# Splitting of the second weight unit into high and low parts moved to GpSimd, with the matching handoff to TensorE in the opening phase

A Trainium2 kernel in raw Bass, reviewed for correctness before it was run.

## The reference

~~~python
import math
import jax, jax.numpy as jnp
from jax import lax
import numpy as np
D_MODEL = 1024
BATCH = 1
SEQ = 512
DEPTH = 1
DEC_BATCH = 8
DEC_SEQ = 4
PAST_LEN = 256
PAGE_SIZE = 128
HEAD_DIM = 64
H_A = 6
H_B = 6
C_GROUPS = 4
C_GROUP_DIM = 64
W_A = H_A * HEAD_DIM
W_B = H_B * HEAD_DIM
W_C = C_GROUPS * C_GROUP_DIM
MIX_WIDTH = W_A + W_B + W_C
IN_WIDTH = 3 * W_A + 3 * W_B + 2 * W_C
MOBA_BLOCK = 256
MOBA_TOPK = 3
MOBA_QBLOCK = 64
SB_QBLOCK = 128
CHUNK = 128
D_FF = 4 * D_MODEL
DEEPNORM_ALPHA = (2 * DEPTH) ** 0.25
DEEPNORM_BETA = (8 * DEPTH) ** -0.25
LN_EPS = 1e-5
kernel_name = 'hymba_moba_stickbreak_gmlp_deepnorm_step'
def layer_norm(x, g, b):
    xf = x.astype(jnp.float32)
    mu = xf.mean(-1, keepdims=True)
    var = jnp.square(xf - mu).mean(-1, keepdims=True)
    return ((xf - mu) * lax.rsqrt(var + LN_EPS) * g + b).astype(x.dtype)
def alibi_slopes(n):
    def pow2(m):
        start = 2.0 ** (-8.0 / m)
        return [start ** (i + 1) for i in range(m)]
    p = 2 ** int(math.floor(math.log2(n)))
    s = pow2(p)
    if p < n:
        s = s + pow2(2 * p)[0::2][: n - p]
    return jnp.asarray(np.array(s, dtype=np.float32))
def moba_attention(q, k, v, q_pos, slopes, q_block):
    Bn, H, Q, D = q.shape
    L = k.shape[2]
    n_blk = -(-L // MOBA_BLOCK)
    pad = n_blk * MOBA_BLOCK - L
    k = jnp.pad(k, ((0, 0), (0, 0), (0, pad), (0, 0)))
    v = jnp.pad(v, ((0, 0), (0, 0), (0, pad), (0, 0)))
    kb = k.reshape(Bn, H, n_blk, MOBA_BLOCK, D)
    vb = v.reshape(Bn, H, n_blk, MOBA_BLOCK, D)
    k_mean = kb.astype(jnp.float32).mean(3)
    k_sel = min(MOBA_TOPK, n_blk)
    scale = HEAD_DIM ** -0.5
    blk_ids = jnp.arange(n_blk)
    offs = jnp.arange(MOBA_BLOCK)
    bi = jnp.arange(Bn)[:, None, None]
    hi = jnp.arange(H)[None, :, None]
    def attend(args):
        qc, pc = args
        qb = pc.shape[0]
        cur = pc // MOBA_BLOCK
        gate = jnp.einsum('bhqd,bhnd->bhqn', qc.astype(jnp.float32), k_mean)
        gate = jnp.where(blk_ids[None, :] < cur[:, None], gate, -jnp.inf)
        _, top = lax.top_k(gate, k_sel)
        sel_ok = top < cur[:, None]
        cur_b = jnp.broadcast_to(cur[:, None], (Bn, H, qb, 1))
        blocks = jnp.concatenate([top, cur_b], -1)
        ok = jnp.concatenate([sel_ok, jnp.ones(cur_b.shape, bool)], -1)
        ns = blocks.shape[-1]
        flat = blocks.reshape(Bn, H, qb * ns)
        kg = kb[bi, hi, flat].reshape(Bn, H, qb, ns, MOBA_BLOCK, D)
        vg = vb[bi, hi, flat].reshape(Bn, H, qb, ns, MOBA_BLOCK, D)
        kpos = blocks[..., None] * MOBA_BLOCK + offs
        s = jnp.einsum('bhqd,bhqnsd->bhqns', qc, kg).astype(jnp.float32) * scale
        dist = (pc[:, None, None] - kpos).astype(jnp.float32)
        s = s - slopes[:, None, None, None] * dist
        mask = ok[..., None] & (kpos <= pc[:, None, None])
        s = jnp.where(mask, s, -jnp.inf)
        p = jax.nn.softmax(s.reshape(Bn, H, qb, ns * MOBA_BLOCK), axis=-1)
        p = p.reshape(Bn, H, qb, ns, MOBA_BLOCK).astype(v.dtype)
        return jnp.einsum('bhqns,bhqnsd->bhqd', p, vg)
    nq = Q // q_block
    qs = q.reshape(Bn, H, nq, q_block, D).transpose(2, 0, 1, 3, 4)
    ps = q_pos.reshape(nq, q_block)
    out = lax.map(attend, (qs, ps))
    return out.transpose(1, 2, 0, 3, 4).reshape(Bn, H, Q, D)
def stick_breaking_attention(q, k, v, q_pos, q_block):
    Bn, H, Q, D = q.shape
    L = k.shape[2]
    kpos = jnp.arange(L)
    scale = HEAD_DIM ** -0.5
    def attend(args):
        qc, pc = args
        z = jnp.einsum('bhqd,bhld->bhql', qc, k).astype(jnp.float32) * scale
        before = kpos[None, :] < pc[:, None]
        log_keep = jnp.where(before, jax.nn.log_sigmoid(-z), 0.0)
        after = lax.cumsum(log_keep, axis=3, reverse=True) - log_keep
        a = jnp.where(before, jnp.exp(jax.nn.log_sigmoid(z) + after), 0.0)
        return jnp.einsum('bhql,bhld->bhqd', a.astype(v.dtype), v)
    nq = Q // q_block
    qs = q.reshape(Bn, H, nq, q_block, D).transpose(2, 0, 1, 3, 4)
    ps = q_pos.reshape(nq, q_block)
    out = lax.map(attend, (qs, ps))
    return out.transpose(1, 2, 0, 3, 4).reshape(Bn, H, Q, D)
def chunk_spatial_gating(u, v, w_s, b_s):
    Bn, T, G, gd = v.shape
    n = min(T, CHUNK)
    w = jnp.tril(w_s[:, :n, :n])
    vc = v.reshape(Bn, T // n, n, G, gd)
    mix = jnp.einsum('gts,bcsgd->bctgd', w, vc) + jnp.transpose(b_s[:, :n])[:, :, None]
    return u * mix.reshape(Bn, T, G, gd)
def gather_pages(cache_l, page_table):
    g = cache_l[page_table]
    return g.reshape(g.shape[0], g.shape[1] * g.shape[2], g.shape[3], g.shape[4])
def hybrid_layer(h, past, q_pos, moba_qb, sb_qb, slopes, w_in, w_out, w_s, b_s,
                 lnc_g, lnc_b, ln1_g, ln1_b, w_ff1, w_ff2, ln2_g, ln2_b):
    Bn, T, _ = h.shape
    z = h @ w_in
    sizes = (W_A, W_A, W_A, W_B, W_B, W_B, W_C, W_C)
    splits = [sum(sizes[: i + 1]) for i in range(len(sizes) - 1)]
    qa, ka, va, qb, kb, vb, uc, vc = jnp.split(z, splits, axis=-1)
    qa = qa.reshape(Bn, T, H_A, HEAD_DIM)
    ka = ka.reshape(Bn, T, H_A, HEAD_DIM)
    va = va.reshape(Bn, T, H_A, HEAD_DIM)
    qb = qb.reshape(Bn, T, H_B, HEAD_DIM)
    kb = kb.reshape(Bn, T, H_B, HEAD_DIM)
    vb = vb.reshape(Bn, T, H_B, HEAD_DIM)
    if past is None:
        fka, fva, fkb, fvb = ka, va, kb, vb
    else:
        pka, pva, pkb, pvb = past
        fka = jnp.concatenate([pka, ka], axis=1)
        fva = jnp.concatenate([pva, va], axis=1)
        fkb = jnp.concatenate([pkb, kb], axis=1)
        fvb = jnp.concatenate([pvb, vb], axis=1)
    bhld = lambda t: t.transpose(0, 2, 1, 3)
    o_a = moba_attention(bhld(qa), bhld(fka), bhld(fva), q_pos, slopes, moba_qb)
    o_b = stick_breaking_attention(bhld(qb), bhld(fkb), bhld(fvb), q_pos, sb_qb)
    uc = jax.nn.gelu(uc).reshape(Bn, T, C_GROUPS, C_GROUP_DIM)
    vc = layer_norm(jax.nn.gelu(vc).reshape(Bn, T, C_GROUPS, C_GROUP_DIM), lnc_g, lnc_b)
    o_c = chunk_spatial_gating(uc, vc, w_s, b_s)
    mixed = jnp.concatenate([
        o_a.transpose(0, 2, 1, 3).reshape(Bn, T, W_A),
        o_b.transpose(0, 2, 1, 3).reshape(Bn, T, W_B),
        o_c.reshape(Bn, T, W_C)], axis=-1)
    h = layer_norm(DEEPNORM_ALPHA * h + mixed @ w_out, ln1_g, ln1_b)
    f = jnp.square(jax.nn.relu(h @ w_ff1)) @ w_ff2
    h = layer_norm(DEEPNORM_ALPHA * h + f, ln2_g, ln2_b)
    return h, (ka, va, kb, vb, vc.reshape(Bn, T, W_C))
def setup_inputs(seed: int = 0) -> dict:
    key = jax.random.key(seed)
    ks = jax.random.split(key, 24)
    n_pages = PAST_LEN // PAGE_SIZE
    n_used = DEC_BATCH * n_pages
    n_pool = n_used + n_used // 4
    f32 = jnp.float32
    nrm = lambda k, shape, s: jax.random.normal(k, shape, f32) * s
    cshape = (DEPTH, n_pool, PAGE_SIZE, H_A, HEAD_DIM)
    cshape_b = (DEPTH, n_pool, PAGE_SIZE, H_B, HEAD_DIM)
    page_table = jax.random.permutation(ks[6], n_pool)[:n_used].astype(jnp.int32).reshape(DEC_BATCH, n_pages)
    w_in = nrm(ks[7], (DEPTH, D_MODEL, IN_WIDTH), D_MODEL ** -0.5)
    col = jnp.arange(IN_WIDTH)
    is_value = ((col >= 2 * W_A) & (col < 3 * W_A)) | ((col >= 3 * W_A + 2 * W_B) & (col < 3 * W_A + 3 * W_B))
    w_in = w_in * jnp.where(is_value, DEEPNORM_BETA, 1.0).astype(f32)
    return {
        'x_prompt': nrm(ks[0], (BATCH, SEQ, D_MODEL), 1.0),
        'x_sample': nrm(ks[1], (DEC_BATCH, DEC_SEQ, D_MODEL), 1.0),
        'cache_k_a': nrm(ks[2], cshape, 1.0),
        'cache_v_a': nrm(ks[3], cshape, 1.0),
        'cache_k_b': nrm(ks[4], cshape_b, 1.0),
        'cache_v_b': nrm(ks[5], cshape_b, 1.0),
        'page_table': page_table,
        'ln_in_g': 1.0 + nrm(ks[8], (D_MODEL,), 0.02),
        'ln_in_b': nrm(ks[9], (D_MODEL,), 0.02),
        'w_in': w_in,
        'w_out': nrm(ks[10], (DEPTH, MIX_WIDTH, D_MODEL), MIX_WIDTH ** -0.5 * DEEPNORM_BETA),
        'w_spatial': nrm(ks[11], (DEPTH, C_GROUPS, CHUNK, CHUNK), CHUNK ** -0.5),
        'b_spatial': 1.0 + nrm(ks[12], (DEPTH, C_GROUPS, CHUNK), 0.1),
        'ln_c_g': 1.0 + nrm(ks[13], (DEPTH, C_GROUPS, C_GROUP_DIM), 0.02),
        'ln_c_b': nrm(ks[14], (DEPTH, C_GROUPS, C_GROUP_DIM), 0.02),
        'ln1_g': 1.0 + nrm(ks[15], (DEPTH, D_MODEL), 0.02),
        'ln1_b': nrm(ks[16], (DEPTH, D_MODEL), 0.02),
        'w_ff1': nrm(ks[17], (DEPTH, D_MODEL, D_FF), D_MODEL ** -0.5 * DEEPNORM_BETA),
        'w_ff2': nrm(ks[18], (DEPTH, D_FF, D_MODEL), D_FF ** -0.5 * DEEPNORM_BETA),
        'ln2_g': 1.0 + nrm(ks[19], (DEPTH, D_MODEL), 0.02),
        'ln2_b': nrm(ks[20], (DEPTH, D_MODEL), 0.02),
    }
def reference(x_prompt, x_sample, cache_k_a, cache_v_a, cache_k_b, cache_v_b, page_table,
              ln_in_g, ln_in_b, w_in, w_out, w_spatial, b_spatial, ln_c_g, ln_c_b,
              ln1_g, ln1_b, w_ff1, w_ff2, ln2_g, ln2_b):
    slopes = alibi_slopes(H_A)
    hp = layer_norm(x_prompt, ln_in_g, ln_in_b)
    hs = layer_norm(x_sample, ln_in_g, ln_in_b)
    pos_p = jnp.arange(SEQ, dtype=jnp.int32)
    pos_s = PAST_LEN + jnp.arange(DEC_SEQ, dtype=jnp.int32)
    st_p = []
    st_s = []
    for l in range(DEPTH):
        params = (w_in[l], w_out[l], w_spatial[l], b_spatial[l], ln_c_g[l], ln_c_b[l],
                  ln1_g[l], ln1_b[l], w_ff1[l], w_ff2[l], ln2_g[l], ln2_b[l])
        hp, sp = hybrid_layer(hp, None, pos_p, min(MOBA_QBLOCK, SEQ), min(SB_QBLOCK, SEQ), slopes, *params)
        past = (gather_pages(cache_k_a[l], page_table), gather_pages(cache_v_a[l], page_table),
                gather_pages(cache_k_b[l], page_table), gather_pages(cache_v_b[l], page_table))
        hs, ss = hybrid_layer(hs, past, pos_s, 1, DEC_SEQ, slopes, *params)
        st_p.append(sp)
        st_s.append(ss)
    k_a_prompt = jnp.stack([s[0] for s in st_p])
    v_a_prompt = jnp.stack([s[1] for s in st_p])
    k_b_prompt = jnp.stack([s[2] for s in st_p])
    v_b_prompt = jnp.stack([s[3] for s in st_p])
    k_a_sample = jnp.stack([s[0] for s in st_s])
    v_a_sample = jnp.stack([s[1] for s in st_s])
    k_b_sample = jnp.stack([s[2] for s in st_s])
    v_b_sample = jnp.stack([s[3] for s in st_s])
    v_c_sample = jnp.stack([s[4] for s in st_s])
    return (hp, hs, k_a_prompt, v_a_prompt, k_b_prompt, v_b_prompt,
            k_a_sample, v_a_sample, k_b_sample, v_b_sample, v_c_sample)
_drawn_inputs = setup_inputs
def setup_inputs(seed=0):
    import zlib
    import numpy as np
    out = dict(_drawn_inputs(seed))
    spreads = {}
    factors = {'b_spatial': 2.86,
     'ln_c_b': 2.917,
     'ln1_g': 7.824,
     'ln1_b': 7.8,
     'ln2_g': 8.055,
     'ln2_b': 8.361}
    for name, (base, spread) in spreads.items():
        noise = np.random.default_rng([zlib.crc32(name.encode()), seed]).standard_normal(out[name].shape)
        drawn = base * np.exp(spread * noise) if base else spread * noise
        out[name] = __import__('jax').numpy.asarray(drawn.astype(out[name].dtype))
    for name, factor in factors.items():
        out[name] = (out[name] * factor).astype(out[name].dtype)
    return out
~~~

## The kernel before

This version passed the check below.

Parts that the change does not touch are left out, as marked.

~~~python
from contextlib import ExitStack
import numpy as np
from concourse import mybir
ALU = mybir.AluOpType
ACT = mybir.ActivationFunctionType
AX_X = mybir.AxisListType.X
F32 = mybir.dt.float32
F32R = mybir.dt.float32r
I32 = mybir.dt.int32
P = 128
D_MODEL = 1024
KT = D_MODEL // P
SEQ = 512
NB = 8
NQ = 4
NS = NB * NQ
T = SEQ + NS
QT = SEQ // P
CUT = NS + 2 * P
WIDE = (T - CUT, CUT)
SAMPLES, PROMPT = slice(0, NS), slice(NS, T)
HD = 64
H = 6
PAIRS = H // 2
W_ATT = H * HD
GROUPS = 4
W_C = GROUPS * HD
PAST = 256
PAGE = 128
PAGES = PAST // PAGE
CHUNK = 128
D_FF = 4 * D_MODEL
SCALE = HD ** -0.5
ALPHA = 2 ** 0.25
EPS = 1e-5
MOBA_BLOCK = 256
MOBA_TOPK = 3
assert max(SEQ, PAST + NQ) <= 2 * MOBA_BLOCK and MOBA_TOPK >= 2
SLOPES = [0.25, 0.0625, 0.015625, 0.00390625, 0.5, 0.125]
NEG = -1e30
SK = PAST + NS
IN_UNITS = 22
OUT_UNITS = D_MODEL // P
FG = 4
NG = D_FF // (P * FG)
FF_UNITS = 2 * NG * FG
UNITS = IN_UNITS + OUT_UNITS + FF_UNITS
STAGE = 2
RING = 4
ITEMS = 2 * PAIRS * QT * 2
K_RING = 8
K_EARLY = 2
K_SLOT = (*range(8), 2, 3, 4, 5, 6, 7, 2, 3)
V_IN_KEYS = {(1, 2): 0, (1, 3): 1, (3, 0): 0, (3, 1): 1, (3, 2): 4, (3, 3): 5}
DVE_CENTRES = 4
X_ORDER = (QT, *range(QT))
C_TILE = (2, 3, 0, 1)
Y_ORDER = (0, 1, QT, 2, 3)
# ... lines 59 to 66 left out
CONST, CONSTS = _pack(("ident", P), ("below_neg", P), ("upto", P), ("mean", P))
S_CONST, S_CONSTS = _pack(("s_bias", 2 * SK), ("s_neg", 2 * SK), ("s_head", W_ATT),
                          ("s_pick", 16), ("s_chunk", NS))
S_ROWS = 4 * SK
def hybrid_layer(nc, x_prompt, x_sample, weights, cache_k_a, cache_v_a, cache_k_b, cache_v_b,
# ... lines 72 to 84 left out
    with ExitStack() as ctx:
        def sb(name, shape, dt=F32, to=None):
            return (to or ctx).enter_context(nc.sbuf_tensor(name, shape, dt))
        def sem(name):
            return ctx.enter_context(nc.semaphore(name))
# ... lines 90 to 93 left out
        m_lo = sb("m_lo", [P, KT, T], F32R)
        w_raw = sb("w_raw", [P, STAGE, KT * P])
        w_hi = sb("w_hi", [P, RING, KT * P], F32R)
        w_lo = sb("w_lo", [P, RING, KT * P], F32R)
        lnp = sb("lnp", [P, 4, KT])
        eps = sb("eps", [P, 1])
# ... lines 100 to 178 left out
        wo_hi = sb("wo_hi", [P, OUT_UNITS - RING, KT * P], F32R, to=wo)
        wo_lo = sb("wo_lo", [P, OUT_UNITS - RING, KT * P], F32R, to=wo)
        wo.close()
        ln2 = sb("ln2", [P, 2, D_MODEL], to=ff)
        gb = sb("gb", [2, D_MODEL], to=ff)
        y_pair = sb("y_pair", [P, 2], to=ff)
        y_rows = sb("y_rows", [2, P], to=ff)
        y_n = sb("y_n", [P, QT + 1, D_MODEL], to=ff)
        y_st = sb("y_st", [P, QT + 1, 12], to=ff)
        y_mv = sb("y_mv", [P, QT + 1, 2], to=ff)
        y_sd = sb("y_sd", [P, QT + 1], to=ff)
        y_rs = sb("y_rs", [P, QT + 1], to=ff)
        y_sh = sb("y_sh", [P, QT + 1], to=ff)
        ff.close()
        acc = ctx.enter_context(nc.psum_tensor("acc", [P, 4, 512], F32))
        s_bank = [ctx.enter_context(nc.psum_tensor(f"s_bank{j}", [P, 512], F32)) for j in range(2)]
        t_bank = ctx.enter_context(nc.psum_tensor("t_bank", [P, 512], F32))
        o_bank = ctx.enter_context(nc.psum_tensor("o_bank", [P, 512], F32))
        def c_(name, r=P, lo=0, hi=None):
            where, t = (CONST, cst) if name in CONST else (S_CONST, s_cst)
            at, n = where[name]
            if t is s_cst and at < S_ROWS:
                t = s_rows
            elif t is s_cst:
                at -= S_ROWS
            return t[0:r, at + lo:at + (n if hi is None else hi)]
        def ident(r):
            return c_("ident", r, 0, r)
        x_loaded = [sem(f"x_loaded{j}") for j in range(QT + 1)]
        const_loaded, const2_loaded, s_const_loaded = sem("const_loaded"), sem("const2_loaded"), sem("s_const_loaded")
        pages_loaded = sem("pages_loaded")
        x_stat = sem("x_stat")
        x_std = sem("x_std")
        x_factors = sem("x_factors")
        x_norm = sem("x_norm")
        xt_ready = sem("xt_ready")
        xn_dve, xn_act = sem("xn_dve"), sem("xn_act")
        x_hi, x_lo = sem("x_hi"), sem("x_lo")
        w0_hi, w0_lo = sem("w0_hi"), sem("w0_lo")
        zeroed, eps1_set = sem("zeroed"), sem("eps1_set")
        bias_ready, sb_ready = sem("bias_ready"), sem("sb_ready")
        w_loaded = [sem(f"w_loaded{j}") for j in range(STAGE)]
        hi_done, lo_done = sem("hi_done"), sem("lo_done")
        half_done = sem("half_done")
        acc_act, acc_dve = sem("acc_act"), sem("acc_dve")
        z_copied, q_copied = sem("z_copied"), sem("q_copied")
        q_stack_hi, q_stack_lo = sem("q_stack_hi"), sem("q_stack_lo")
        k_stack_hi, k_stack_lo = sem("k_stack_hi"), sem("k_stack_lo")
        kv_turned = sem("kv_turned")
        kv_act = sem("kv_act")
        kv_new_ready = sem("kv_new_ready")
        kv_out = [sem(f"kv_out{j}") for j in range(2)]
        s_ready = sem("s_ready")
        row_maxed, max_ready = sem("row_maxed"), sem("max_ready")
        p_written = sem("p_written")
        rsum_inverted = sem("rsum_inverted")
        stick_left = sem("stick_left")
        p_scaled = sem("p_scaled")
        pt_ready, pt_read = sem("pt_ready"), sem("pt_read")
        o_ready = sem("o_ready")
        mhi_ready, m_ready = sem("mhi_ready"), sem("m_ready")
        gelu_done = sem("gelu_done")
        vt_ready, vt_read = sem("vt_ready"), sem("vt_read")
        vt_zero, wbd_zero = sem("vt_zero"), sem("wbd_zero")
        v_steps, v_sq = sem("v_steps"), sem("v_sq")
        g_loaded, wbd_loaded, wsp_ready = sem("g_loaded"), sem("wbd_loaded"), sem("wsp_ready")
        wsp_loaded = sem("wsp_loaded")
        mix_ready = sem("mix_ready")
        mix_steps = sem("mix_steps")
        mix_hi, mix_lo = sem("mix_hi"), sem("mix_lo")
        kp_loaded = [sem(f"kp_loaded{j}") for j in range(K_RING)]
        vp_loaded = [sem(f"vp_loaded{j}") for j in range(8)]
        s_scores_done = sem("s_scores_done")
        s_maxed, s_max_negated = sem("s_maxed"), sem("s_max_negated")
        s_probs_written = sem("s_probs_written")
        s_stick_left = sem("s_stick_left")
        s_scaled = sem("s_scaled")
# ... lines 256 to 296 left out
        OWN = (slice(0, HD), slice(HD, P))
        Q_PARTS = (slice(0, 2 * P), slice(2 * P, SEQ))
# ... lines 299 to 309 left out
        TURNS = [(0, 0), (0, 1), (1, 0), (1, 1), (2, 0), (2, 1), (3, 0), (4, 0), (3, 1), (4, 1)]
# ... lines 311 to 317 left out
        def values_of(gi, b4, pg):
            if (gi, b4) in V_IN_KEYS:
                return keys_of(V_IN_KEYS[gi, b4])[:, pg].rearrange("p c k -> p (c k)")
            if gi == 1:
                return w_raw[:, b4, W_ATT * pg:W_ATT * (pg + 1)]
            return v_pg[:, b4 - 1, pg, :] if b4 else v_pg0[:, pg, :]
        def values_sem(gi, b4):
# ... lines 325 to 328 left out
        MLP_HEAD = [("up", 0), ("up", 1), ("down", 0)]
        MLP_BODY = [("up", 2), ("down", 1), ("up", 3), ("down", 2)]
        MLP_ROUNDS = (NG - 2) // 2
        MLP_TAIL = [("last", NG - 1)]
        UPS, DOWNS = FG, KT
# ... lines 334 to 338 left out
        OUT_ORDER = [(0, m) for m in range(RING)] + [(1, 0)] + [(0, m) for m in range(RING, KT)] \
            + [(1, m) for m in range(1, KT)]
        ACT0, DVE0 = act_reads(FF0), dve_reads(FF0)
        DVE_END = DVE0 + NG * (UPS + 2 * DOWNS)
# ... lines 343 to 357 left out
        def _(sp):
# ... lines 359 to 365 left out
            def load_unit(u, slot, count):
                if count is not None:
                    sp.wait_ge(lo_done, count)
                sp.dma_start(w_raw[:, slot, :], weights[u]).then_inc(w_loaded[slot], 16)
            def load_first(u):
                load_unit(u, u % STAGE, u - STAGE + 1 if u >= STAGE else None)
# ... lines 372 to 431 left out
            for g in range(GROUPS):
                j, g2 = divmod(g, 2)
                sp.dma_start(bsp[HD * g2:HD * (g2 + 1), j, :],
                             b_spatial[g:g + 1, :].to_broadcast([HD, CHUNK])).then_inc(g_loaded, 16)
            sp.wait_ge(lo_done, IN_UNITS + RING)
            load_values(1, 0)
            load_values(1, 1)
# ... lines 439 to 460 left out
                sp.dma_start(ln2[:, j, :], row.to_broadcast([P, D_MODEL])).then_inc(ln2_loaded, 16)
            def store(o, j, done, count):
                t = Y_ORDER[o]
                dst = y_prompt[0, P * t:P * (t + 1), :] if t < QT else y_sample.rearrange("b t d -> (b t) d")
                sp.wait_ge(done, count)
                sp.dma_start(dst[:, 512 * j:512 * (j + 1)],
                             y_n[0:rows[t], o, 512 * j:512 * (j + 1)]).then_inc(y_written, 16)
            for n in range(5):
                store(n // 2, (1, 0)[n % 2], y_pool_done, n + 1)
            store(3, 0, y_act_done, 1)
            store(4, 0, y_dve_done, 1)
            store(3, 1, y_act_done, 2)
            store(2, 0, y_pool_done, 6)
            store(4, 1, y_dve_done, 2)
            sp.wait_ge(y_written, 16 * 2 * (QT + 1))
            for j in range(2):
                sp.wait_ge(kv_out[j], 16 * 6)
            sp.wait_ge(samples_written, 16 * 5)
        @block.gpsimd
        def _(pool):
            def lo_part(slot, stage, u):
                pool.wait_ge(hi_done, u)
                for a in range(0, KT * P, 2 * P):
                    part = slice(a, a + 2 * P)
                    op = pool.tensor_tensor(w_lo[:, slot, part], w_raw[:, stage, part],
                                            w_hi[:, slot, part].bitcast(F32), ALU.subtract)
                op.then_inc(lo_done, 1)
            pool.memset(eps[:, :], EPS).then_inc(zeroed, 1)
            pool.memset(eps1[:, :], EPS / ALPHA ** 2).then_inc(eps1_set, 1)
            for y in range(2):
                pool.memset(qbd[y][:, :, :, :], 0.0).then_inc(zeroed, 1)
            pool.wait_ge(w_loaded[0], 16)
            pool.tensor_copy(w_hi[:, 0, :], w_raw[:, 0, :]).then_inc(w0_hi, 1)
            pool.wait_ge(w0_hi, 1)
            for a in range(4):
                part = slice(2 * P * a, 2 * P * (a + 1))
                pool.tensor_tensor(w_lo[:, 0, part], w_raw[:, 0, part], w_hi[:, 0, part].bitcast(F32),
                                   ALU.subtract).then_inc(w0_lo if a < 3 else lo_done, 1)
            lo_part(1, 1, 1)
            lo_part(2, 2 % STAGE, 2)
            lo_part(3, 3 % STAGE, 3)
            def keep_samples(i):
                y, p = divmod(i, PAIRS)
                if i == 0:
                    pool.wait_ge(zeroed, 3)
                pool.wait_ge(acc_act, 3 * i + 3)
                pool.wait_ge(acc_dve, 3 * i + 3)
                for h in range(2):
                    r = slice(HD * h, HD * (h + 1))
                    pool.tensor_copy(qbd[y][r, :, p, 8 * p + NQ * h:8 * p + NQ * (h + 1)],
                                     z_q[i % 2][r, SAMPLES].rearrange("d (b q) -> d b q", q=NQ)).then_inc(q_copied, 1)
                    pool.wait_ge(q_copied, 2 * i + h + 1)
                pool.tensor_copy(k_new[y][:, p, :], z_kv[i % 2][:, 0, SAMPLES]).then_inc(z_copied, 1)
            for u in range(4, IN_UNITS + RING):
                lo_part(u % RING, u % STAGE, u)
                if u in (10, 12):
                    pool.wait_ge(s_const_loaded, 32)
                    a = 2 * ((u - 10) // 2)
                    src = c_("s_bias" if a == 0 else "s_neg")
                    pool.tensor_copy(sb_r[:, a:a + 2, :], src.rearrange("p (g k) -> p g k", k=SK)).then_inc(sb_ready, 1)
                if u >= 7 and (u - 7) % 3 == 0 and (u - 7) // 3 < 6:
                    pool.wait_ge(lo_done, u + 1)
                    keep_samples((u - 7) // 3)
            pool.wait_ge(wbd_zero, 1)
            for b in range(NB):
                pool.dma_start(wbd[NQ * b:NQ * (b + 1), :, NQ * b:NQ * (b + 1)],
                               w_spatial[0:NQ, :, 0:NQ]).then_inc(wbd_loaded, 16)
            pool.wait_ge(wsp_loaded, 16)
            for g in range(GROUPS):
                pool.tensor_tensor(wsp[:, g, :], wsp[:, g, :], c_("upto"), ALU.mult).then_inc(wsp_ready, 1)
            pool.wait_ge(wbd_loaded, 16 * NB)
            for g in range(GROUPS):
                pool.tensor_tensor(wbd[:, g, :], wbd[:, g, :], c_("s_chunk", NS), ALU.mult).then_inc(wsp_ready, 1)
            for u in range(IN_UNITS + RING, FF0):
                pool.wait_ge(hi_done, u)
                pool.tensor_tensor(wo_lo[:, u - IN_UNITS - RING, :], w_raw[:, u % STAGE, :],
                                   wo_hi[:, u - IN_UNITS - RING, :].bitcast(F32), ALU.subtract).then_inc(lo_done, 1)
            for u in range(FF0, FF0 + RING):
                lo_part(u % RING, u % STAGE, u)
            pool.wait_ge(mean_copied, 2)
            for k in range(DVE_CENTRES, KT):
                pool.tensor_tensor(res[:, k, halves(1)], res[:, k, halves(1)], mean_b[:, halves(1)],
                                   ALU.subtract).then_inc(centred_pool, 1)
            def segment(kind, par, prev, c):
                if prev is None:
                    return
                for j in range(FG):
                    lo_part((FF0 + j) % RING, (FF0 + j) % STAGE, c["unit"] + j)
                if c["unit"] == FF0 + FG:
                    pool.wait_ge(norm1_lo, 2 * KT)
# ... lines 551 to 554 left out
            pool.wait_ge(ln2_loaded, 32)
            pool.wait_ge(lo_done, UNITS)
            for k in range(KT):
                cols = slice(P * k, P * (k + 1))
                pool.tensor_tensor(w_raw[:, 0, cols], ln2[:, 0, cols], c_("ident"), ALU.mult).then_inc(diag_ready, 1)
            for n in range(6):
                o, j = n // 2, (1, 0)[n % 2]
# ... lines 562 to 568 left out
        def _(act):
            def hi_part(slot, stage, u, used, loaded):
                if used is not None:
                    act.wait_ge(half_done, used)
                act.wait_ge(w_loaded[stage], loaded)
                act.activation(w_hi[:, slot, :], w_raw[:, stage, :], ACT.Copy).then_inc(hi_done, 1)
            def hi_unit(u):
                hi_part(u % RING, u % STAGE, u, max(3, 2 * (u - RING + 1)), 16 * (u // STAGE + 1))
            act.wait_ge(zeroed, 1)
            act.activation(warm[:, :], eps[:, :], ACT.Sqrt)
# ... lines 579 to 581 left out
                act.wait_ge(x_stat, 3 * (o + 1))
                act.activation(x_sd[0:r, t:t + 1], x_mv[0:r, t, 1:2], ACT.Sqrt,
                               bias=eps[0:r, 0:1]).then_inc(x_std, 1)
            def x_normal(o, cols):
                t = X_ORDER[o]
                r = rows[t]
                act.wait_ge(x_factors, 2 * (o + 1))
                act.activation(xin[0:r, t, cols], xin[0:r, t, cols], ACT.Identity, bias=x_sh[0:r, t:t + 1],
                               scale=x_rs[0:r, t:t + 1]).then_inc(x_norm, 1)
            def x_own(q):
                hf, k, bank, own = x_step(q)
                if own:
                    act.wait_ge(xt_ready, q + 1)
                    act.activation(x_n[:, k, halves(hf)], bank, ACT.Identity, bias=lnp[:, 1, k:k + 1],
                                   scale=lnp[:, 0, k:k + 1]).then_inc(xn_act, 1)
            def x_high(q):
                hf, k, bank, own = x_step(q)
                if own:
                    act.wait_ge(xn_act, q // 3 + 1)
                else:
                    act.wait_ge(xn_dve, q - (q + 1) // 3 + 1)
                act.activation(h_hi[:, k, halves(hf)], x_n[:, k, halves(hf)], ACT.Copy).then_inc(x_hi, 1)
            for o in range(2):
                x_std_step(o)
                x_normal(o, slice(0, D_MODEL))
            x_std_step(2)
            x_normal(2, slice(0, D_MODEL // 2))
            x_normal(2, slice(D_MODEL // 2, D_MODEL))
            x_std_step(3)
            act.wait_ge(const_loaded, 32)
            for q in range(2 * KT):
                if q + 1 < 2 * KT:
                    x_own(q + 1)
                x_high(q)
                if q == 1:
                    x_normal(3, slice(0, D_MODEL))
                if q == 2:
                    x_std_step(4)
                if q == 0:
                    hi_part(1, 1, 1, None, 16)
                if q == 4:
                    x_normal(4, slice(0, D_MODEL))
                if q == 7:
                    hi_part(2, 0, 2, None, 32)
                if q == 11:
                    hi_part(3, 1, 3, None, 32)
            act.wait_ge(const2_loaded, 32)
            act.activation(dist_r[:, :], dist[:, :], ACT.Copy).then_inc(bias_ready, 1)
            for h in range(H):
                act.activation(sid_r[:, h, :], c_("ident"), ACT.Copy, scale=SLOPES[h]).then_inc(bias_ready, 1)
            act.activation(id_r[:, :], c_("ident"), ACT.Copy).then_inc(bias_ready, 1)
            act.activation(below_r[:, :], c_("below_neg"), ACT.Copy).then_inc(bias_ready, 1)
            def read_half(u):
                i, j = divmod(u, 3)
                act.wait_ge(half_done, 2 * u + 1 if u >= 3 else (3, 4, 6)[u])
                src = acc[:, 0, 0:WIDE[0]] if u >= 3 else first_bank(u, 0)
                if u >= 18:
                    act.activation(z_c[:, C_TILE[u - 18], halves(0)], src, ACT.Copy).then_inc(acc_act, 1)
                    return
                if i >= 2 and j == 0:
                    act.wait_ge(z_copied, i - 1)
                    act.wait_ge(q_stack_lo, 8 * (i - 1))
                if i >= 2 and j == 1:
                    act.wait_ge(k_stack_lo, 2 * (i - 1))
                if j == 0:
                    act.activation(z_q[i % 2][:, halves(0)], src, ACT.Copy, scale=SCALE).then_inc(acc_act, 1)
                else:
                    act.activation(z_kv[i % 2][:, j - 1, halves(0)], src, ACT.Copy).then_inc(acc_act, 1)
            def stack_q_hi(i, part):
                cols = Q_PARTS[part]
                act.wait_ge(acc_act, 3 * i + 1)
                act.wait_ge(acc_dve, 3 * i + 1)
                if i:
                    act.wait_ge(s_ready, 8 * (i - 1) + 4 * (part + 1))
                for h in range(2):
                    src = z_q[i % 2][OWN[h], NS + cols.start:NS + cols.stop]
                    for order in range(2):
                        act.activation(q_st[OWN[h ^ order], h, order, cols], src, ACT.Copy).then_inc(q_stack_hi, 1)
# ... lines 660 to 796 left out
            def hi_out(u):
                act.wait_ge(w_loaded[u % STAGE], 16 * (u // STAGE + 1))
                act.activation(wo_hi[:, u - IN_UNITS - RING, :], w_raw[:, u % STAGE, :], ACT.Copy).then_inc(hi_done, 1)
            def read_out(q):
                hf, m = OUT_ORDER[q]
                act.wait_ge(half_done, 2 * IN_UNITS + q + 1)
                act.activation(res[:, m, halves(hf)], out_bank(q), ACT.Copy).then_inc(acc_act, 1)
            def hi_ff(j):
                u = FF0 + j
                hi_part(u % RING, u % STAGE, u, 2 * IN_UNITS + OUT_ORDER.index((1, j)) + 1, 16 * (u // STAGE + 1))
            def relu_half(j, c):
                act.wait_ge(half_done, 2 * c["tile"] + j + 1)
# ... lines 809 to 854 left out
            def segment(kind, par, prev, c):
# ... lines 856 to 865 left out
                for j in range(FG):
# ... lines 867 to 876 left out
                    used = j + 1 + UPS if prev is None else 2 * (j + 1) if kind == "up" else 4 * (j + 1)
                    hi_part((FF0 + j) % RING, (FF0 + j) % STAGE, u + RING, c["tile"] * 2 + used,
                            c["unit"] * (16 // STAGE) + 16 * ((j + RING) // STAGE + 1))
            mlp(act, segment)
# ... lines 881 to 899 left out
        def _(dve):
# ... lines 901 to 923 left out
            def x_rest(q):
# ... lines 925 to 930 left out
                dve.tensor_tensor(h_lo[:, k, halves(hf)], x_n[:, k, halves(hf)],
                                  h_hi[:, k, halves(hf)].bitcast(F32), ALU.subtract).then_inc(x_lo, 1)
            for o in range(3):
                x_stats(o, 0)
# ... lines 935 to 952 left out
            def read_half(u):
# ... lines 954 to 966 left out
                else:
                    dve.tensor_copy(z_kv[i % 2][:, j - 1, halves(1)], src).then_inc(acc_dve, 1)
            def stack_q_lo(i, part):
                cols = Q_PARTS[part]
                for h in range(2):
                    dve.wait_ge(q_stack_hi, 8 * i + 4 * part + 2 * h + 1)
                    z = z_q[i % 2][OWN[h], NS + cols.start:NS + cols.stop]
                    hi = q_st[OWN[h], h, 0, cols].bitcast(F32)
                    for order in range(2):
                        dve.tensor_tensor(q_st[OWN[1 - (h ^ order)], h, order, cols], z, hi,
                                          ALU.subtract).then_inc(q_stack_lo, 1)
            def stack_k_lo(i):
                for h in range(2):
                    dve.wait_ge(k_stack_hi, 2 * i + h + 1)
                    dve.tensor_tensor(k_st(i)[OWN[1 - h], h, :], z_kv[i % 2][OWN[h], 0, PROMPT],
                                      k_st(i)[OWN[h], h, :].bitcast(F32), ALU.subtract).then_inc(k_stack_lo, 1)
            read_half(0)
            read_half(1)
# ... lines 985 to 1020 left out
            for n in range(ITEMS + 4):
# ... lines 1022 to 1033 left out
                if i >= 1 and s == 3:
                    dve.wait_ge(mhi_ready, i)
                    dve.scalar_tensor_tensor(m_lo[:, i - 1, PROMPT], o_bank[:, :], 1 / ALPHA,
                                             m_hi[:, i - 1, PROMPT].bitcast(F32), ALU.mult,
                                             ALU.subtract).then_inc(m_ready, 1)
                if n == 1 or i and n < ITEMS and s == 0:
                    stack_q_lo(i, 1)
# ... lines 1041 to 1081 left out
            dve.wait_ge(v_steps, 2)
            dve.tensor_tensor(vg, vg, bc(1), ALU.subtract).then_inc(v_steps, 1)
            s_mask(0)
            dve.wait_ge(v_sq, 1)
# ... lines 1086 to 1099 left out
            def mix_rest(count, cols):
                dve.wait_ge(mix_hi, count)
                dve.scalar_tensor_tensor(m_lo[:, 6:8, cols], z_c[:, 0:2, cols], 1 / ALPHA,
                                         m_hi[:, 6:8, cols].bitcast(F32), ALU.mult, ALU.subtract).then_inc(mix_lo, 1)
            for gi in range(1, 5):
                g = gi - 1
# ... lines 1106 to 1114 left out
                dve.scalar_tensor_tensor(m_lo[:, 3 * y:3 * y + 3, dst],
                                         s_bank[1][:, 0:48].rearrange("p (t c) -> p t c", c=16), 1 / ALPHA,
                                         m_hi[:, 3 * y:3 * y + 3, dst].bitcast(F32), ALU.mult,
                                         ALU.subtract).then_inc(s_lo_done, 1)
                if gi == 1:
                    dve.wait_ge(g_loaded, 16 * (2 + GROUPS))
# ... lines 1121 to 1135 left out
            def centre(hf, ks):
                dve.wait_ge(mean_copied, hf + 1)
                for k in ks:
                    dve.tensor_tensor(res[:, k, halves(hf)], res[:, k, halves(hf)], mean_b[:, halves(hf)],
                                      ALU.subtract).then_inc(centred, 1)
            def normed(hf, k):
                dve.scalar_tensor_tensor(res[:, k, halves(hf)], res[:, k, halves(hf)], lnp[:, 2, k:k + 1],
                                         rstd_b[:, halves(hf)], ALU.mult, ALU.mult).then_inc(scaled, 1)
            def h1_rest(hf, k):
                dve.wait_ge(norm1_hi, KT * hf + k + 1)
                dve.scalar_tensor_tensor(h_lo[:, k, halves(hf)], res[:, k, halves(hf)], lnp[:, 3, k:k + 1],
                                         h_hi[:, k, halves(hf)].bitcast(F32), ALU.add, ALU.subtract).then_inc(norm1_lo, 1)
            def res_part(hf):
                return lambda k: res[:, k, halves(hf)]
            def sq_part(k, width):
                return sq[:, k, 0:width]
            def add_up(total, part, hf, k, counter):
                if k == 0:
                    return
                if k > 1:
                    dve.wait_ge(counter, (KT - 1) * hf + k - 1)
                first = part(0) if k == 1 else total[:, halves(hf)]
                dve.tensor_tensor(total[:, halves(hf)], first, part(k), ALU.add).then_inc(counter, 1)
            dve.wait_ge(samples_written, 16 * 5)
            dve.wait_ge(s_lo_done, 4)
# ... lines 1161 to 1199 left out
            def up_tile(j, par, cols, sq_sem, sq_count, hi_sem, hi_count):
# ... lines 1201 to 1204 left out
                return dve.tensor_tensor(m_lo[:, FG * par + j, cols], hid[:, j % 2, cols],
                                         m_hi[:, FG * par + j, cols].bitcast(F32), ALU.subtract)
            def norm2_stats(o, j):
                r = rows[Y_ORDER[o]]
# ... lines 1209 to 1223 left out
            def norm2_centre(o, j):
                cols = slice(512 * j, 512 * (j + 1))
                dve.scalar_tensor_tensor(y_n[:, o, cols], y_banks(o)[j], y_mv[:, o, 0:1], ln2[:, 0, cols],
                                         ALU.subtract, ALU.mult).then_inc(y_centred, 1)
            def norm2_finish(o, j, centred_count):
                cols = slice(512 * j, 512 * (j + 1))
# ... lines 1230 to 1303 left out
        def _(pe):
# ... lines 1305 to 1317 left out
            for o, t in enumerate((QT, 0, 1)):
# ... lines 1319 to 1321 left out
                spin((3, 2, 4)[o], SEQ // 2)
            def product(wh, wl, slot, cols, hi, lo, ks, out, hf, part=slice(None), fresh=True):
                work = [(k, pas) for k in range(len(ks)) for pas in range(3)]
                for k, pas in work[part]:
                    w = (wh, wh, wl)[pas]
                    x = (hi, lo, hi)[pas]
                    last = k == len(ks) - 1 and pas == 2
                    mm = pe.matmul(out, w[:, slot, cols(k)], x[:, ks[k], halves(hf)],
                                   start=(fresh and k == 0 and pas == 0), stop=last)
                    if last:
                        mm.then_inc(half_done, 1)
            def cols(k):
                return slice(P * k, P * (k + 1))
            def in_unit(u, c):
                if c == 0:
                    pe.wait_ge(lo_done, u + 1)
                    if u:
                        pe.wait_ge(acc_act, u)
                if c == 4 and u:
                    pe.wait_ge(acc_dve, u)
                hf = c // 4
                product(w_hi, w_lo, u % RING, cols, h_hi, h_lo, range(KT), acc[:, hf, 0:WIDE[hf]], hf,
                        slice(6 * (c % 4), 6 * (c % 4 + 1)))
            def first_unit(u, q):
                hf, k, _, _ = x_step(q)
                product(w_hi, w_lo, u, cols, h_hi, h_lo, range(KT), first_bank(u, hf), hf, slice(3 * k, 3 * k + 3))
            def turn_next(q):
                if q == 4:
                    pe.wait_ge(x_norm, 4)
                if q == KT:
                    pe.wait_ge(x_norm, 6)
                for t in (QT, 0, 1) if q < KT else (2, 3):
                    turn_x(q, t)
            for q in range(KT):
                pe.wait_ge(x_lo, q + 1)
                if q % 2 == 0:
                    pe.wait_ge(*((w0_lo, q // 2 + 1) if q < 6 else (lo_done, 1)))
                first_unit(0, q)
                turn_next(q + 4)
                if q == 4:
                    pe.wait_ge(lo_done, 2)
                if q >= 4:
                    first_unit(1, q - 4)
            for q in range(4, KT):
                first_unit(1, q)
                pe.wait_ge(x_lo, KT + q - 3)
                turn_next(q + 8)
            for q in range(KT, 2 * KT):
                pe.wait_ge(x_lo, q + 1)
                first_unit(0, q)
                first_unit(1, q)
            pe.wait_ge(lo_done, 3)
            pe.wait_ge(acc_dve, 1)
            for q in range(KT):
                first_unit(2, q)
            pe.wait_ge(acc_act, 1)
            for q in range(KT, 2 * KT):
                first_unit(2, q)
            pe.wait_ge(bias_ready, H + 3)
            def scores(n):
                i, s, t, h, L = item(n)
                b = n % 2
                if n >= 2:
                    pe.wait_ge(p_written, n - 1)
                if s == 0:
                    pe.wait_ge(k_stack_hi, 2 * (i + 1))
                    pe.wait_ge(k_stack_lo, 2 * (i + 1))
                if s in (0, 4):
                    pe.wait_ge(q_stack_hi, 8 * i + 4 * (s // 4 + 1))
                    pe.wait_ge(q_stack_lo, 8 * i + 4 * (s // 4 + 1))
                out = s_bank[b]
                q = q_st[:, h, :, P * t:P * (t + 1)]
                k = k_st(i)[:, h, 0:L]
                if i < PAIRS:
                    pe.matmul(out[:, 0:L], sid_r[:, 2 * i + h, :], dist_r[:, SEQ - L:SEQ], start=True, stop=False)
                    pe.matmul(out[:, 0:L], q[:, 0, :], k, start=False, stop=False)
                    pe.matmul(out[:, 0:L], q[:, 1, :], k, start=False, stop=True).then_inc(s_ready, 1)
                else:
                    pe.matmul(out[:, 0:L], q[:, 0, :], k, start=True, stop=False)
                    pe.matmul(out[:, 0:L], q[:, 1, :], k, start=False, stop=False)
                    pe.matmul(out[:, L - P:L], id_r[:, :], below_r[:, :], start=False, stop=True).then_inc(s_ready, 1)
            def turn_probs(n):
                i, s, t, h, L = item(n)
# ... lines 1405 to 1487 left out
            def out_half(q, ks=range(KT)):
                hf, m = OUT_ORDER[q]
                if ks[0] == 0:
                    pe.wait_ge(lo_done, IN_UNITS + m + 1)
                    if q >= 4:
                        pe.wait_ge(acc_act, IN_UNITS + q - 3)
                    pe.matmul(out_bank(q), id_r[:, :], h_hi[:, m, halves(hf)], start=True, stop=False)
                    pe.matmul(out_bank(q), id_r[:, :], h_lo[:, m, halves(hf)], start=False, stop=False)
                wh, wl, slot = (w_hi, w_lo, (IN_UNITS + m) % RING) if m < RING else (wo_hi, wo_lo, m - RING)
                product(wh, wl, slot, cols, m_hi, m_lo, range(KT), out_bank(q), hf,
                        slice(3 * ks[0], 3 * (ks[-1] + 1)), fresh=False)
# ... lines 1499 to 1603 left out
            for q in range(4, 2 * KT):
                step, after = {KT + 1: (mean_step, 4), KT + 4: (var_step, 2)}.get(q, (None, KT))
                out_half(q, range(0, after))
                if step:
                    step(0)
                    out_half(q, range(after, KT))
            def up_half(j, hf, part=slice(None)):
                product(w_hi, w_lo, (FF0 + j) % RING, cols, h_hi, h_lo, range(KT),
                        acc[:, 2 * (j % 2) + hf, 0:WIDE[hf]], hf, part)
            def down_half(j, mj, par, out, hf):
                product(w_hi, w_lo, (FF0 + j) % RING, lambda f: slice(2 * P * f + P * mj, 2 * P * f + P * (mj + 1)),
                        m_hi, m_lo, [FG * par + f for f in range(FG)], out, hf)
            def segment(kind, par, prev, c):
                first = (0, 2) if prev == "down" else (1, 1)
                if kind == "up" and prev is None:
                    for hf in range(2):
                        for j in range(UPS):
                            if hf == 0:
                                pe.wait_ge(lo_done, c["unit"] + j + 1)
                            if j < 2:
                                pe.wait_ge(acc_act, c["act"] - (1 if j + hf == 0 else 0))
# ... lines 1625 to 1641 left out
                elif kind == "up":
                    for j in range(UPS):
                        pe.wait_ge(lo_done, c["unit"] + (j + 1))
                        a, d = (j - 1, j - 1) if j else (-first[0], -first[1])
                        pe.wait_ge(acc_act, c["act"] + a)
# ... lines 1647 to 1649 left out
                elif kind == "down":
                    pe.wait_ge(hid_lo_done, (c["down"] + 1) * FG)
                    for j in range(FG):
                        pe.wait_ge(lo_done, c["unit"] + (j + 1))
                        for mj in range(2):
                            m = 2 * j + mj
# ... lines 1656 to 1660 left out
                else:
                    pe.wait_ge(hid_lo_done, (c["down"] + 1) * FG)
                    for q in range(2 * DOWNS):
                        hf, m = 1 - q // DOWNS, q % DOWNS
                        if q < DOWNS and m % 2 == 0:
                            pe.wait_ge(lo_done, c["unit"] + m // 2 + 1)
                        if q <= KT:
                            pe.wait_ge(acc_dve, c["dve"] + (q - 3 if q >= 4 else 0 if q >= 2 else -2))
# ... lines 1669 to 1698 left out
            for j in range(2):
                for m in range(4):
                    pe.matmul(acc[:, 2 + j, P * m:P * (m + 1)], res[:, 4 * j + m, tile_cols(Y_ORDER[3])],
                              w_raw[:, 0, P * (4 * j + m):P * (4 * j + m + 1)], start=(m == 0), stop=False)
            pe.wait_ge(y_mean_neg, 1)
            pe.wait_ge(y_std, 4)
# ... lines 1705 to 1764 left out
_OUTS = [("y_prompt", (1, SEQ, D_MODEL)), ("y_sample", (NB, NQ, D_MODEL)),
# ... lines 1766 to 1770 left out
def kernel(x_prompt, x_sample, cache_k_a, cache_v_a, cache_k_b, cache_v_b, page_table, ln_in_g,
# ... lines 1772 to 1793 left out
    for name, v in arrays.items():
        arrays[name] = v = np.ascontiguousarray(v)
        args.append(nc.dram_tensor(name, v.shape, mybir.dt.from_np(v.dtype), kind="ExternalInput").ap())
    for name, shape in _OUTS:
        args.append(nc.dram_tensor(name, shape, F32, kind="ExternalOutput").ap())
# ... lines 1799 to 1802 left out
~~~

## The change

The opening phase normalises and transposes the input while the first weight units are split into float32r high and low parts. This change takes the high part of unit 1 off ScalarE, which is busy with the input chain, and gives it to GpSimd, which already splits unit 0. The low part is produced in four quarters, counted by a new semaphore `w1_lo`. TensorE can therefore begin unit 1's products once the first quarter exists instead of waiting for the whole unit.

~~~diff
--- before.py
+++ after.py
@@ -213,9 +213,9 @@
         x_norm = sem("x_norm")
         xt_ready = sem("xt_ready")
         xn_dve, xn_act = sem("xn_dve"), sem("xn_act")
         x_hi, x_lo = sem("x_hi"), sem("x_lo")
-        w0_hi, w0_lo = sem("w0_hi"), sem("w0_lo")
+        w0_hi, w0_lo, w1_lo = sem("w0_hi"), sem("w0_lo"), sem("w1_lo")
         zeroed, eps1_set = sem("zeroed"), sem("eps1_set")
         bias_ready, sb_ready = sem("bias_ready"), sem("sb_ready")
         w_loaded = [sem(f"w_loaded{j}") for j in range(STAGE)]
         hi_done, lo_done = sem("hi_done"), sem("lo_done")
@@ -495,9 +495,15 @@
             for a in range(4):
                 part = slice(2 * P * a, 2 * P * (a + 1))
                 pool.tensor_tensor(w_lo[:, 0, part], w_raw[:, 0, part], w_hi[:, 0, part].bitcast(F32),
                                    ALU.subtract).then_inc(w0_lo if a < 3 else lo_done, 1)
-            lo_part(1, 1, 1)
+            pool.wait_ge(w_loaded[1], 16)
+            pool.tensor_copy(w_hi[:, 1, :], w_raw[:, 1, :]).then_inc(hi_done, 1)
+            pool.wait_ge(hi_done, 1)
+            for a in range(4):
+                part = slice(2 * P * a, 2 * P * (a + 1))
+                pool.tensor_tensor(w_lo[:, 1, part], w_raw[:, 1, part], w_hi[:, 1, part].bitcast(F32),
+                                   ALU.subtract).then_inc(w1_lo if a < 3 else lo_done, 1)
             lo_part(2, 2 % STAGE, 2)
             lo_part(3, 3 % STAGE, 3)
             def keep_samples(i):
                 y, p = divmod(i, PAIRS)
@@ -616,10 +622,8 @@
                 if q == 1:
                     x_normal(3, slice(0, D_MODEL))
                 if q == 2:
                     x_std_step(4)
-                if q == 0:
-                    hi_part(1, 1, 1, None, 16)
                 if q == 4:
                     x_normal(4, slice(0, D_MODEL))
                 if q == 7:
                     hi_part(2, 0, 2, None, 32)
@@ -1357,13 +1361,15 @@
                 if q % 2 == 0:
                     pe.wait_ge(*((w0_lo, q // 2 + 1) if q < 6 else (lo_done, 1)))
                 first_unit(0, q)
                 turn_next(q + 4)
-                if q == 4:
-                    pe.wait_ge(lo_done, 2)
                 if q >= 4:
+                    if q % 2 == 0:
+                        pe.wait_ge(w1_lo, (q - 4) // 2 + 1)
                     first_unit(1, q - 4)
             for q in range(4, KT):
+                if q % 2 == 0:
+                    pe.wait_ge(*((w1_lo, 3) if q == 4 else (lo_done, 2)))
                 first_unit(1, q)
                 pe.wait_ge(x_lo, KT + q - 3)
                 turn_next(q + 8)
             for q in range(KT, 2 * KT):
~~~

## The check

The check is the build for the chip, then a run in the instruction-level simulator with its race detector on. The run must end, and the outputs must be finite and agree with the reference within bounds. The ways it can end:

A. it passes
B. a data race: two accesses to the same memory (SBUF, PSUM or DRAM) that nothing orders, a PSUM bank conflict among them
C. a semaphore race: a wait that different increments can meet, or an increment or clear that is not ordered with a wait and can change what the wait sees
D. deadlock or hang: instructions wait on each other for ever, whether the build finds the cycle, the simulator stops, or the run times out
E. NaN or inf turns up in an output or on the way
F. wrong values: finite, but they differ from the reference by more than the check allows
G. a read of memory that was never written or still holds another tile's data, or an access out of bounds
H. the build refuses the kernel: no space, an operand or instruction that the hardware rules do not allow, or a check of the builder such as low-precision accumulation
I. the chip stops the program with an error

## The review, before the run

**`w1_lo` and `lo_done` counts.** The four subtracts give `w1_lo` three increments and `lo_done` its second. Each quarter is 256 columns, so it covers two values of k.
- In TensorE's first loop, q = 4 and q = 6 wait for `w1_lo` 1 and 2, then use k = 0..3.
- In the second loop, q = 4 waits for `w1_lo` 3 and q = 6 waits for `lo_done` 2, covering k = 4..7.
- Later passes of unit 1 reuse quarters already waited for.
- `first_unit(2, q)` still waits for `lo_done` 3.

No quarter is read early and no count is out of reach.

**`w_raw` stage 1.** The copy waits for `w_loaded[1]` at 16. Unit 3 reloads that stage only after `lo_done` reaches 2, which follows the last subtract. Safe.

**`w_hi` and `w_lo` slot 1.** The next high writer is unit 5 through `hi_unit`, which waits for `half_done` 4. That is the end of unit 1's second half, since the order is unit 0, unit 1, unit 0, unit 1. Safe.

**Deadlock.** GpSimd waits only for the unit 1 load and for its own copy. TensorE's `turn_next(q + 4)` at q = 4 is issued before the new `w1_lo` wait, so step 8 of the input chain is not held by it. No cycle found.

**Dtypes and numerics.** The fp32 to float32r `tensor_copy` on GpSimd is the form already used for unit 0. The operands are in SBUF and the shapes match. Values should not move.

**PSUM.** TensorE's program order is unchanged and only its waits move. The old `lo_done` 2 wait ordered TensorE only behind ScalarE work up to q = 0, so no bank reuse appears to rest on it.

**`hi_done`.** This semaphore previously had one producer, ScalarE, which incremented it for units 1, 2, 3 and so on in program order. A count of u therefore meant that unit u's high part was done. It now has two producers:
- GpSimd: `pool.tensor_copy(w_hi[:, 1, :], w_raw[:, 1, :]).then_inc(hi_done, 1)`
- ScalarE: `hi_part(2, 0, 2, None, 32)` at q == 7, and the later units.

GpSimd then runs `pool.wait_ge(hi_done, 1)` to learn that its own copy has landed. For that to be sound, ScalarE's unit 2 increment must come after GpSimd's. The possible orderings are these.

1. `hi_part(2, ...)` has `used` None, so it waits only for `w_loaded[0]` at 32. That load waits for `lo_done` ≥ 2 − 2 + 1 = 1. That count comes from unit 0's last subtract, which precedes the unit 1 copy in GpSimd's program.
2. ScalarE's input chain by q == 7 has run `x_own(8)`, which needs `xt_ready` 9, that is, transpose step 8. TensorE issues step 8 as `turn_next(q + 4)` at q = 4, before `pe.wait_ge(w1_lo, 1)`. Only step 9 would follow that wait.
3. `x_high(7)` depends on VectorE's step 7, whose transpose is issued at q = 3, earlier still.

None of these places ScalarE's first increment after GpSimd's. If GpSimd is slow, ScalarE can raise `hi_done` to 1 for unit 2. GpSimd's wait then passes while the unit 1 copy is in flight, and the subtract reads unfinished `w_hi` data. The GpSimd page of the Trainium skill says that completion gates only whatever waits on the instruction's semaphore, so program order does not stand in for this wait.

In ordinary timing the copy ends well before unit 2 has been loaded and converted, so values would probably be right. The fault is that two unordered increments can meet one wait, which the race detector should report. Unit 0 avoids this with its own `w0_hi`. A separate `w1_hi` for the copy and its wait, with the later `hi_done` waits lowered by one, would remove it.

From unit 3 on, `lo_done` 2 orders ScalarE's increments after the copy. `lo_part(2, ...)` at count 2 needs both producers, so it is sound.

The least trusted place is `pool.wait_ge(hi_done, 1)`.

Chances: A 15%, B 5%, C 76%, D 1%, E 0.5%, F 1%, G 0.5%, H 0.5%, I 0.5%.

Forecast: C

## The result

The version failed with a semaphore race.

~~~text
SemaphoreRace: Activation (I-1213) increments semaphore 127:hi_done from 1 to 2 and is not ordered after Pool (I-591)'s wait for it >= 1, which can be met by Pool (I-589) (incremented it to 1) and also by this update: on hardware the wait may pass after either.
~~~

## The repair

A later version passed the same check. Against the failing version:

~~~diff
--- before.py
+++ after.py
@@ -208,19 +208,19 @@
         const_loaded, const2_loaded, s_const_loaded = sem("const_loaded"), sem("const2_loaded"), sem("s_const_loaded")
         pages_loaded = sem("pages_loaded")
         x_stat = sem("x_stat")
         x_std = sem("x_std")
         x_factors = sem("x_factors")
         x_norm = sem("x_norm")
         xt_ready = sem("xt_ready")
         xn_dve, xn_act = sem("xn_dve"), sem("xn_act")
         x_hi, x_lo = sem("x_hi"), sem("x_lo")
-        w0_hi, w0_lo, w1_lo = sem("w0_hi"), sem("w0_lo"), sem("w1_lo")
+        w0_hi, w0_lo, w1_hi, w1_lo = sem("w0_hi"), sem("w0_lo"), sem("w1_hi"), sem("w1_lo")
         zeroed, eps1_set = sem("zeroed"), sem("eps1_set")
         bias_ready, sb_ready = sem("bias_ready"), sem("sb_ready")
         w_loaded = [sem(f"w_loaded{j}") for j in range(STAGE)]
         hi_done, lo_done = sem("hi_done"), sem("lo_done")
         half_done = sem("half_done")
         acc_act, acc_dve = sem("acc_act"), sem("acc_dve")
         z_copied, q_copied = sem("z_copied"), sem("q_copied")
         q_stack_hi, q_stack_lo = sem("q_stack_hi"), sem("q_stack_lo")
         k_stack_hi, k_stack_lo = sem("k_stack_hi"), sem("k_stack_lo")
@@ -473,38 +473,38 @@
             store(2, 0, y_pool_done, 6)
             store(4, 1, y_dve_done, 2)
             sp.wait_ge(y_written, 16 * 2 * (QT + 1))
             for j in range(2):
                 sp.wait_ge(kv_out[j], 16 * 6)
             sp.wait_ge(samples_written, 16 * 5)
         @block.gpsimd
         def _(pool):
             def lo_part(slot, stage, u):
-                pool.wait_ge(hi_done, u)
+                pool.wait_ge(hi_done, u - 1)
                 for a in range(0, KT * P, 2 * P):
                     part = slice(a, a + 2 * P)
                     op = pool.tensor_tensor(w_lo[:, slot, part], w_raw[:, stage, part],
                                             w_hi[:, slot, part].bitcast(F32), ALU.subtract)
                 op.then_inc(lo_done, 1)
             pool.memset(eps[:, :], EPS).then_inc(zeroed, 1)
             pool.memset(eps1[:, :], EPS / ALPHA ** 2).then_inc(eps1_set, 1)
             for y in range(2):
                 pool.memset(qbd[y][:, :, :, :], 0.0).then_inc(zeroed, 1)
             pool.wait_ge(w_loaded[0], 16)
             pool.tensor_copy(w_hi[:, 0, :], w_raw[:, 0, :]).then_inc(w0_hi, 1)
             pool.wait_ge(w0_hi, 1)
             for a in range(4):
                 part = slice(2 * P * a, 2 * P * (a + 1))
                 pool.tensor_tensor(w_lo[:, 0, part], w_raw[:, 0, part], w_hi[:, 0, part].bitcast(F32),
                                    ALU.subtract).then_inc(w0_lo if a < 3 else lo_done, 1)
             pool.wait_ge(w_loaded[1], 16)
-            pool.tensor_copy(w_hi[:, 1, :], w_raw[:, 1, :]).then_inc(hi_done, 1)
-            pool.wait_ge(hi_done, 1)
+            pool.tensor_copy(w_hi[:, 1, :], w_raw[:, 1, :]).then_inc(w1_hi, 1)
+            pool.wait_ge(w1_hi, 1)
             for a in range(4):
                 part = slice(2 * P * a, 2 * P * (a + 1))
                 pool.tensor_tensor(w_lo[:, 1, part], w_raw[:, 1, part], w_hi[:, 1, part].bitcast(F32),
                                    ALU.subtract).then_inc(w1_lo if a < 3 else lo_done, 1)
             lo_part(2, 2 % STAGE, 2)
             lo_part(3, 3 % STAGE, 3)
             def keep_samples(i):
                 y, p = divmod(i, PAIRS)
                 if i == 0:
@@ -532,19 +532,19 @@
                 pool.dma_start(wbd[NQ * b:NQ * (b + 1), :, NQ * b:NQ * (b + 1)],
                                w_spatial[0:NQ, :, 0:NQ]).then_inc(wbd_loaded, 16)
             pool.wait_ge(wsp_loaded, 16)
             for g in range(GROUPS):
                 pool.tensor_tensor(wsp[:, g, :], wsp[:, g, :], c_("upto"), ALU.mult).then_inc(wsp_ready, 1)
             pool.wait_ge(wbd_loaded, 16 * NB)
             for g in range(GROUPS):
                 pool.tensor_tensor(wbd[:, g, :], wbd[:, g, :], c_("s_chunk", NS), ALU.mult).then_inc(wsp_ready, 1)
             for u in range(IN_UNITS + RING, FF0):
-                pool.wait_ge(hi_done, u)
+                pool.wait_ge(hi_done, u - 1)
                 pool.tensor_tensor(wo_lo[:, u - IN_UNITS - RING, :], w_raw[:, u % STAGE, :],
                                    wo_hi[:, u - IN_UNITS - RING, :].bitcast(F32), ALU.subtract).then_inc(lo_done, 1)
             for u in range(FF0, FF0 + RING):
                 lo_part(u % RING, u % STAGE, u)
             pool.wait_ge(mean_copied, 2)
             for k in range(DVE_CENTRES, KT):
                 pool.tensor_tensor(res[:, k, halves(1)], res[:, k, halves(1)], mean_b[:, halves(1)],
                                    ALU.subtract).then_inc(centred_pool, 1)
             def segment(kind, par, prev, c):
~~~

## Which parts matter

Each of these was run through the same check:

- only the part of the repair at lines 217 to 217 (from `w0_hi, w0_lo, w1_lo = sem("w0_hi"), sem("w0_lo"), sem("w1_lo")`) of the failing version: failed with a semaphore race, as before
- only the part of the repair at lines 482 to 482 (from `pool.wait_ge(hi_done, u)`) of the failing version: failed with a data race ("RaceCondition: Single-core race (core 0) / READ(w_raw) without proper synchronization with prior op WRITE(w_raw) that updates w_loaded0 to 32, but this READ only waited on w_loaded0 >= 16. The prior op is SDMA packets on HWDGE queue of SP (qSPDynamicHW) engines 0,1,2,3,4,5,6,7,8,9,10,11,12,13,14,15 (#12 on engine 0). / Prior Instruction I-65 :  SP DMACopy wait:S[lo_done]>=1 out=[dt.float32@w_raw_set:[[2048, 128], [1, 1024]]] in=[dt.float32@weights_set+262144:[[1024, 128], [1, 1024]]] queue=qSPDynamicHW mode=Copy oob_is_err=True cce_op=AluOpType.bypass si")
- only the part of the repair at lines 541 to 541 (from `pool.wait_ge(hi_done, u)`) of the failing version: failed with a semaphore race, as before
- the repair without its part at lines 482 to 482 (from `pool.wait_ge(hi_done, u)`) of the failing version: deadlocked ("DeadlockException: Deadlock detected! / simulate(): machine quiescent with 47 timeline(s) still parked — deadlock: /   core 0 I-1863: parked on SemWait { wait: SyncWait { sync_type: semaphore, id: 197, ant_name: Some("s_picked"), wait_mode: sem_ge_imm, wait_value: Some(2), wait_reg: None }, receive_overhead_ns: 8 }")
- the repair without its part at lines 500 to 501 (from `pool.tensor_copy(w_hi[:, 1, :], w_raw[:, 1, :]).then_inc(hi_done, 1)`) of the failing version: failed with a data race ("RaceCondition: Single-core race (core 0) / READ(w_raw) without proper synchronization with prior op WRITE(w_raw) that updates w_loaded0 to 32, but this READ only waited on w_loaded0 >= 16. The prior op is SDMA packets on HWDGE queue of SP (qSPDynamicHW) engines 0,1,2,3,4,5,6,7,8,9,10,11,12,13,14,15 (#12 on engine 0). / Prior Instruction I-65 :  SP DMACopy wait:S[lo_done]>=1 out=[dt.float32@w_raw_set:[[2048, 128], [1, 1024]]] in=[dt.float32@weights_set+262144:[[1024, 128], [1, 1024]]] queue=qSPDynamicHW mode=Copy oob_is_err=True cce_op=AluOpType.bypass si")
- the repair without its part at lines 541 to 541 (from `pool.wait_ge(hi_done, u)`) of the failing version: deadlocked ("DeadlockException: Deadlock detected! / simulate(): machine quiescent with 18 timeline(s) still parked — deadlock: /   core 0 I-1919: parked on SemWait { wait: SyncWait { sync_type: semaphore, id: 130, ant_name: Some("half_done"), wait_mode: sem_ge_imm, wait_value: Some(53), wait_reg: None }, receive_overhead_ns: 8 }")

## Why

**The fault.** Two lines added on GpSimd cause it: `pool.tensor_copy(w_hi[:, 1, :], w_raw[:, 1, :]).then_inc(hi_done, 1)` and `pool.wait_ge(hi_done, 1)`. ScalarE also increments `hi_done`, in `hi_part`, `hi_unit` and `hi_out`. The wait asks for a count, and either engine can supply the first increment.

The message names the second supplier as the Activation update from 1 to 2. GpSimd has one increment of `hi_done` in the printed code, so this is ScalarE's first. In code order that is `hi_part(2, 0, 2, None, 32)`, because the change removed `hi_part(1, 1, 1, None, 16)`.

Nothing places that increment after the wait:
- `hi_part(2, ...)` has `used` None and waits only for `w_loaded[0]` at 32.
- The load of unit 2 waits for `lo_done` at 2 - 2 + 1 = 1, which is unit 0's last subtract. That precedes the unit 1 copy in GpSimd's program.
- ScalarE reaches q == 7 after `x_own(8)`. TensorE issues transpose step 8 in `turn_next(q + 4)` at q = 4, before its new wait on `w1_lo`.

In the run GpSimd came first (0 to 1). The checker objects that the other order was possible.

**The repair.** The copy increments `w1_hi` and the wait reads `w1_hi`, which has one producer. ScalarE is again the only producer of `hi_done`. Its first increment now means unit 2, so unit u is count u - 1, and both GpSimd waits on `hi_done` drop by one. This is a cure: the wait can be met only by the copy it stands for. The whole repair passed.

**The parts.** Leaving out any one of the three parts after the declaration made the check fail.
- The declaration alone, and the wait in the `wo_lo` loop alone, leave the semaphore race.
- With `u - 1` in `lo_part` but the copy still on `hi_done`, `lo_part(2, ...)` waits for 1, which GpSimd's own copy meets. Unit 2's read of `w_raw` then has only the earlier wait for 16 behind it. That fits the reported data race. The source offset 262144 is 2 × 131072 elements, so the write is unit 2's load. Leaving out lines 500 to 501 gives the same message.
- Without the change in `lo_part`, each wait for u needs the high part of unit u + 1. GpSimd's `lo_part` for unit 25 then needs unit 26. `sp.wait_ge(lo_done, IN_UNITS + RING)` waits for 26, which is unit 25's low part, before values are loaded into `w_raw`. If unit 26's load follows that wait, the ring closes there. The load's place is left out, and the printed waiter is on `s_picked`.
- Without the change in the `wo_lo` loop, unit 29 waits for `hi_done` 29, which would now come from unit 30, `hi_ff(0)`. The parked wait for `half_done` 53 equals 2 × 22 + 8 + 1, the count in `read_out(8)`. `OUT_ORDER[8]` is (0, 7), and `out_half(8)` waits for `lo_done` 30, unit 29's low part. The deadlock follows if `hi_ff(0)` comes after `read_out(8)` on ScalarE. That order is left out, and VectorE could also be the one parked.

**Not settled.** No run shows wrong data from the failing version. The exact rings of the two deadlocks rest partly on omitted lines. The repair without its declaration was not run.

## On a chip

Harm is possible in principle: if ScalarE's increment arrived first, the subtract could start before the copy of `w_hi[:, 1, :]` had landed. The Trainium skill's GPSIMD page says completion gates only what waits on the semaphore, but its measured stale reads concern partitions written by a different Q7 core, whereas this copy and subtract use the same partitions. Unit 2's load and conversion would also have to overtake one copy, so wrong values on a chip are not shown.

## The review in hindsight

The review was right, and its deciding step was to treat a count as a claim about who produced it: "It now has two producers". It then searched for an edge putting ScalarE's first increment after GpSimd's wait, through the load of unit 2, `x_own(8)` and `x_high(7)`, and found none. The tool reported the same pair of updates and the same wait.

It also separated this wait from `lo_part(2, ...)` at count 2 and from unit 3, whose load needs `lo_done` 2. Its remedy, a separate `w1_hi` with the later waits lowered by one, is what the repair did. The partial runs show that the lowering is needed both in `lo_part` and in the `wo_lo` loop.

One support reaches further than the page's measurements, though the statement it took from the page is there. It used the GPSIMD page to argue that program order does not replace the wait. That page's stale-read hazard is between different Q7 cores, and this elementwise pair stays on the same partitions. The forecast does not depend on this, because the race is in the semaphore.

## What to carry to other kernels

When work moves to another engine, check every semaphore it incremented: a count that named a unit under one producer may name nothing under two. For each wait, list all increments that could meet it, and find an ordering edge that puts the unwanted ones after the wait or after the increments it counts. If the moved step gets its own semaphore, recount every remaining wait on the old one; the partial runs here deadlocked or raced when one of these pieces was missed.
